# A change to a kernel

A Trainium2 kernel in Tile. Each change is traced through the code before it is run; then its result is given, and at the end why.

## The inputs

From the reference program:

~~~python
D_MODEL = 1024
BATCH = 1
SEQ = 256
DEPTH = 2
ATT_HEADS = 8
ATT_HEAD_DIM = 64
ATT_WIDTH = ATT_HEADS * ATT_HEAD_DIM
POOL_GROUPS = 4
POOL_GROUP_DIM = 64
POOL_WIDTH = POOL_GROUPS * POOL_GROUP_DIM
POOL_WINDOWS = (2, 4, 8, 16)
HGRN_HEADS = 4
HGRN_KEY_DIM = 64
HGRN_VAL_DIM = 64
HGRN_WIDTH = HGRN_HEADS * HGRN_KEY_DIM
MIX_WIDTH = ATT_WIDTH + POOL_WIDTH + HGRN_HEADS * HGRN_VAL_DIM
DILATED_GROUPS = ((128, 1), (512, 4), (2048, 16))
NUM_BUCKETS = 32
MAX_DISTANCE = 1024
HGRN_CHUNK = 64
D_FF = 2816
IN_SPLITS = (ATT_WIDTH, ATT_WIDTH, ATT_WIDTH, POOL_WIDTH,
             HGRN_WIDTH, HGRN_HEADS * HGRN_VAL_DIM, HGRN_WIDTH, HGRN_WIDTH,
             HGRN_HEADS * HGRN_VAL_DIM)
IN_COLS = sum(IN_SPLITS)
EPS = 1e-6
NEG = -1e30
kernel_name = "hybrid_dilated_pool_hgrn2_encoder"
_drawn_inputs = setup_inputs
def setup_inputs(seed: int = 0) -> dict:
    key = jax.random.key(seed)
    ks = jax.random.split(key, 20)
    nrm = lambda k, shape, sc: jax.random.normal(k, shape, jnp.float32) * sc
    return {
        "x": nrm(ks[0], (BATCH, SEQ, D_MODEL), 1.0),
        "ffn1_norm": 1.0 + nrm(ks[1], (DEPTH, D_MODEL), 0.1),
        "ffn1_w_gate": nrm(ks[2], (DEPTH, D_MODEL, D_FF), D_MODEL ** -0.5),
        "ffn1_w_up": nrm(ks[3], (DEPTH, D_MODEL, D_FF), D_MODEL ** -0.5),
        "ffn1_w_down": nrm(ks[4], (DEPTH, D_FF, D_MODEL), D_FF ** -0.5),
        "mix_norm": 1.0 + nrm(ks[5], (DEPTH, D_MODEL), 0.1),
        "w_in": nrm(ks[6], (DEPTH, D_MODEL, IN_COLS), D_MODEL ** -0.5),
        "q_norm": 1.0 + nrm(ks[7], (DEPTH, ATT_HEADS, ATT_HEAD_DIM), 0.1),
        "k_norm": 1.0 + nrm(ks[8], (DEPTH, ATT_HEADS, ATT_HEAD_DIM), 0.1),
        "rel_bias": nrm(ks[9], (NUM_BUCKETS, ATT_HEADS), 0.5),
        "pool_w": nrm(ks[10], (DEPTH, POOL_GROUPS, POOL_GROUP_DIM, POOL_GROUP_DIM), POOL_GROUP_DIM ** -0.5),
        "pool_scale": 1.0 + nrm(ks[11], (DEPTH, POOL_WIDTH), 0.1),
        "hgrn_lb_logits": nrm(ks[12], (2, DEPTH, HGRN_WIDTH), 1.0),
        "hgrn_norm": 1.0 + nrm(ks[13], (DEPTH, HGRN_VAL_DIM), 0.1),
        "w_out": nrm(ks[14], (DEPTH, MIX_WIDTH, D_MODEL), MIX_WIDTH ** -0.5),
        "ffn2_norm": 1.0 + nrm(ks[15], (DEPTH, D_MODEL), 0.1),
        "ffn2_w_gate": nrm(ks[16], (DEPTH, D_MODEL, D_FF), D_MODEL ** -0.5),
        "ffn2_w_up": nrm(ks[17], (DEPTH, D_MODEL, D_FF), D_MODEL ** -0.5),
        "ffn2_w_down": nrm(ks[18], (DEPTH, D_FF, D_MODEL), D_FF ** -0.5),
    }
def setup_inputs(seed=0):
    import zlib
    import numpy as np
    out = dict(_drawn_inputs(seed))
    spreads = {}
    factors = {'q_norm': 4.349, 'k_norm': 4.621}
    for name, (base, spread) in spreads.items():
        noise = np.random.default_rng([zlib.crc32(name.encode()), seed]).standard_normal(out[name].shape)
        drawn = base * np.exp(spread * noise) if base else spread * noise
        out[name] = __import__('jax').numpy.asarray(drawn.astype(out[name].dtype))
    for name, factor in factors.items():
        out[name] = (out[name] * factor).astype(out[name].dtype)
    return out
~~~

## The kernel

This version passes the check below.

~~~python
from contextlib import ExitStack
import numpy as np
import concourse.bass as bass
import concourse.tile as tile
from concourse import mybir
F32 = mybir.dt.float32
F32R = mybir.dt.float32r
U8 = mybir.dt.uint8
AF = mybir.ActivationFunctionType
ALU = mybir.AluOpType
PSUM = bass.MemoryType.PSUM
DRAM = bass.MemoryType.DRAM
P = 128
D = 1024
T = 256
KC = D // P
DFF = 2816
NB = DFF // 256
DEPTH = 2
EPS = 1e-6
NEG = -1e30
LEVELS = (1, 2, 4, 8, 16, 32, 64)
C_GAIN = 0
C_QG = 48
C_KG = 56
C_PS = 64
C_HN = 68
C_LB = 70
C_PW = 78
N_PRM = C_PW + 512
K_ID = 0
K_BO = 128
K_NSEL = 256
K_EPS = 257
K_ONE = 258
K_CNT = 260
N_CST = K_CNT + 512
HALF = 1024
IN_NAMES = ("hq", "zp", "q0", "q1", "k0", "k1", "hi", "v0", "v1", "hg")
TOKEN_MAJOR = ("hi", "v0", "v1")
LOOK = 4
FFN_HALVES = 6 * NB
IN_HALVES = 24
OUT_HALVES = 8
N_HALVES = DEPTH * (2 * FFN_HALVES + IN_HALVES + OUT_HALVES)
class Trunk:
    def __init__(self, ctx, tc, x_in, wall, prm_in, rel_in, cst_in, cst2_in, msk_in, y_out):
        self.tc, self.nc = tc, tc.nc
        self.wall, self.y_out = wall, y_out
        nc = self.nc
        pool = lambda name, bufs=1, **k: ctx.enter_context(tc.tile_pool(name=name, bufs=bufs, **k))
        self.cp = pool("const")
        self.stg = pool("stage", 4)
        self.whl = pool("whl", LOOK + 1)
        self.xp = pool("xp")
        self.wk = pool("wk", 2)
        self.mx = pool("mx")
        self.pg = pool("pg", 4, space=PSUM)
        self.py = pool("py", 4, space=PSUM)
        self.dr = pool("dr", space=DRAM)
        self.stage_t, self.split_t = {}, {}
        self.n_dma = 0
        self.n_split = 0
        self.cur = 0
        self.x = self.cp.tile([P, KC, T], F32, name="x")
        self.prm = self.cp.tile([P, N_PRM], F32, name="prm")
        self.cst = self.cp.tile([P, N_CST], F32, name="cst")
        self.msk = self.cp.tile([P, len(LEVELS), P], U8, name="msk")
        self.ones = self.cp.tile([P, P], F32, name="ones")
        self.bias = self.cp.tile([P, 2, 8, T], F32, name="bias")
        self.reset = self.cp.tile([P, 16, 64], F32, name="reset")
        self.lbc = self.cp.tile([P, 3, 4], F32, name="lbc")
        self.qgs = self.cp.tile([P, 8], F32, name="qgs")
        xr = x_in.rearrange("p (k t) -> p k t", k=KC)
        for j in range(4):
            nc.sync.dma_start(self.x[:, 2 * j:2 * j + 2, :], xr[:, 2 * j:2 * j + 2, :])
        nc.scalar.dma_start(self.prm, prm_in)
        nc.scalar.dma_start(self.cst, cst_in)
        self.feed_dma(0)
        self.ident = self.cst[:, K_ID:K_ID + P]
        self.bones = self.cst[:, K_BO:K_BO + P]
        self.eps = self.cst[:, K_EPS:K_EPS + 1]
        self.one = self.cst[:, K_ONE:K_ONE + 1]
        nc.vector.memset(self.ones, 1.0)
        self.rel_in, self.cst2_in, self.msk_in = rel_in, cst2_in, msk_in
    def feed_dma(self, upto):
        nc = self.nc
        while self.n_dma <= min(upto, N_HALVES - 1):
            t = self.stg.tile([P, HALF], F32, tag="stage", name="stage")
            nc.sync.dma_start(t, self.wall[self.n_dma])
            self.stage_t[self.n_dma] = t
            self.n_dma += 1
    def feed_split(self, upto):
        nc = self.nc
        while self.n_split <= min(upto, N_HALVES - 1):
            i = self.n_split
            self.feed_dma(i)
            st = self.stage_t.pop(i)
            hi = self.whl.tile([P, HALF], F32R, tag="hi", name="whi")
            lo = self.whl.tile([P, HALF], F32R, tag="lo", name="wlo")
            nc.scalar.activation(hi, st, AF.Copy)
            nc.vector.tensor_tensor(lo, st, hi.bitcast(F32), op=ALU.subtract)
            self.split_t[i] = (hi, lo)
            self.n_split += 1
    def ahead(self, i):
        self.feed_dma(i + LOOK + 4)
        self.feed_split(i + LOOK)
    def mm3(self, out, wh, wl, ah, al, start, stop):
        nc = self.nc
        nc.tensor.matmul(out, lhsT=wh, rhs=ah, start=start, stop=False, skip_group_check=True)
        nc.tensor.matmul(out, lhsT=wh, rhs=al, start=False, stop=False, skip_group_check=True)
        nc.tensor.matmul(out, lhsT=wl, rhs=ah, start=False, stop=stop, skip_group_check=True)
    def half(self, i, n):
        hi, lo = self.split_t[i]
        v = lambda t: t.rearrange("p (k c) -> p k c", k=n)
        return v(hi), v(lo)
    def proj_pair(self, i0, accs, mid=None):
        self.ahead(i0)
        ws = [self.half(i0 + n, KC) for n in range(4)]
        order = [(kc, n) for kc in range(4) for n in range(4)] + [(kc, n) for n in range(4) for kc in range(4, KC)]
        for kc, n in order:
            if (kc, n) == (KC - 1, 1) and mid is not None:
                mid()
            wh, wl = ws[n]
            self.mm3(accs[n // 2][:, n % 2, :], wh[:, kc, :], wl[:, kc, :], self.xh[:, kc, :], self.xl[:, kc, :],
                     start=(kc == 0 and n % 2 == 0), stop=(kc == KC - 1 and n % 2 == 1))
    def proj_half(self, i, acc, c):
        self.ahead(i)
        wh, wl = self.half(i, KC)
        for kc in range(KC):
            self.mm3(acc[:, c, :], wh[:, kc, :], wl[:, kc, :], self.xh[:, kc, :], self.xl[:, kc, :],
                     start=(kc == 0 and c == 0), stop=(kc == KC - 1 and c == 1))
    def tok_half(self, i, acc, c):
        self.ahead(i)
        wh, wl = self.half(i, 4)
        for tt in range(2):
            for kk in range(4):
                k = 4 * c + kk
                self.mm3(acc[:, tt, :], self.xh[:, k, tt * P:tt * P + P], self.xl[:, k, tt * P:tt * P + P],
                         wh[:, kk, :], wl[:, kk, :], start=(k == 0 and tt == 0), stop=(k == KC - 1 and tt == 1))
    def down(self, i, ys, ah, al, first, last, post=None):
        for c in range(KC):
            if c % 4 == 0:
                self.ahead(i + c // 4)
                wh, wl = self.half(i + c // 4, 2)
            s = slice(c % 4 * P, c % 4 * P + P)
            for f in range(2):
                self.mm3(ys[c // 2][:, c % 2, :], wh[:, f, s], wl[:, f, s], ah[:, f, :], al[:, f, :],
                         start=(first and c % 2 == 0 and f == 0), stop=(last and f == 1 and c % 2 == 1))
            if post is not None and c % 2 == 1:
                post(c // 2)
    def t2(self, name, dt=F32):
        return self.wk.tile([P, 2, T], dt, tag="t2", name=name, bufs=8)
    def new_xt(self):
        self.xh = self.xp.tile([P, KC, T], F32R, tag="xh", name="xh", bufs=2)
        self.xl = self.xp.tile([P, KC, T], F32R, tag="xl", name="xl", bufs=2)
        self.sf = self.wk.tile([P, T], F32, tag="sf", name="sf", bufs=1)
    def norm_pair(self, stage, j):
        nc = self.nc
        for k in (2 * j, 2 * j + 1):
            g = self.prm[:, C_GAIN + stage * 8 + k:C_GAIN + stage * 8 + k + 1]
            nc.scalar.activation(self.xh[:, k, :], self.x[:, k, :], AF.Copy, scale=g)
            nc.vector.scalar_tensor_tensor(self.xl[:, k, :], self.x[:, k, :], g, self.xh[:, k, :].bitcast(F32),
                                           op0=ALU.mult, op1=ALU.subtract)
        sq = self.t2("sq")
        nc.scalar.activation(sq, self.x[:, 2 * j:2 * j + 2, :], AF.Square)
        if j == 3 and stage % 3 != 2:
            self.tables = self.tc.keep_in_program_order(
                nc.scalar.preload_act_table_set("natural_log_exp_and_others"))
        if j == 0:
            nc.gpsimd.tensor_tensor(self.sf, sq[:, 0, :], sq[:, 1, :], op=ALU.add)
        else:
            nc.gpsimd.tensor_tensor(sq[:, 0, :], sq[:, 0, :], sq[:, 1, :], op=ALU.add)
            nc.gpsimd.tensor_tensor(self.sf, self.sf, sq[:, 0, :], op=ALU.add)
    def rms(self, cols=False):
        nc = self.nc
        n = 2 * T if cols else T
        ps = self.pg.tile([P, 512], F32, tag="g", name="ssq")
        nc.tensor.matmul(ps[:, 0:T], lhsT=self.ones, rhs=self.sf, start=True, stop=not cols, skip_group_check=True)
        if cols:
            for tt in range(2):
                nc.tensor.matmul(ps[:, T + tt * P:T + tt * P + P], lhsT=self.sf[:, tt * P:tt * P + P], rhs=self.ones,
                                 start=False, stop=(tt == 1), skip_group_check=True)
        r = self.wk.tile([P, 512], F32, tag="r", name="r", bufs=1)
        with self.tc.issue_after(self.tables.ins):
            nc.scalar.activation(r[:, 0:n], ps[:, 0:n], AF.Ln, scale=1.0 / D, bias=self.eps)
        nc.scalar.activation(r[:, 0:n], r[:, 0:n], AF.Exp, scale=-0.5)
        self.r = r
    def rb(self):
        return self.r[:, None, 0:T].to_broadcast([P, 2, T])
    def ffn(self, stage, post):
        nc = self.nc
        i0 = self.cur
        seq = []
        for b in range(NB):
            seq += [("g", b), ("u", b)]
            if b:
                seq.append(("d", b - 1))
        seq.append(("d", NB - 1))
        idx = {s: i0 + 2 * n for n, s in enumerate(seq)}
        hs = {}
        ys = None
        for b in range(NB):
            if b == 4 and stage == 0:
                self.setup()
            ga = self.pg.tile([P, 2, T], F32, tag="g", name="ga")
            ua = self.pg.tile([P, 2, T], F32, tag="g", name="ua")
            if b == 0:
                self.proj_pair(idx["g", 0], (ga, ua), mid=self.rms)
            else:
                for c in range(2):
                    self.proj_half(idx["g", b] + c, ga, c)
                for c in range(2):
                    self.proj_half(idx["u", b] + c, ua, c)
            g2 = self.t2("g2")
            u2 = self.t2("u2")
            hh = self.t2("hh", F32R)
            hl = self.t2("hl", F32R)
            nc.vector.tensor_tensor(g2, ga, self.rb(), op=ALU.mult)
            nc.scalar.activation(g2, g2, AF.Silu)
            nc.vector.tensor_tensor(u2, ua, self.rb(), op=ALU.mult)
            nc.vector.tensor_tensor(u2, u2, g2, op=ALU.mult)
            nc.scalar.activation(hh, u2, AF.Copy)
            nc.vector.tensor_tensor(hl, u2, hh.bitcast(F32), op=ALU.subtract)
            hs[b] = (hh, hl)
            if b == 0:
                ys = [self.py.tile([P, 2, T], F32, tag="y", name="ya") for _ in range(4)]
            else:
                self.down(idx["d", b - 1], ys, *hs[b - 1], first=(b == 1), last=False)
        nxt = self.xt_hook(stage)
        def fin(j):
            nc.vector.scalar_tensor_tensor(self.x[:, 2 * j:2 * j + 2, :],
                                           ys[j], 0.5,
                                           self.x[:, 2 * j:2 * j + 2, :], op0=ALU.mult, op1=ALU.add)
            post(j)
        nxt()
        self.down(idx["d", NB - 1], ys, *hs[NB - 1], first=False, last=True, post=fin)
        self.cur = i0 + FFN_HALVES
    def xt_hook(self, stage):
        return self.new_xt if stage < 5 else (lambda: None)
    def out_pair(self, j):
        nc = self.nc
        yr = self.y_out.rearrange("p (k t) -> p k t", k=KC)
        nc.sync.dma_start(yr[:, 2 * j:2 * j + 2, :], self.x[:, 2 * j:2 * j + 2, :])
    def setup(self):
        nc = self.nc
        cst2 = self.mx.tile([32, 1024], F32, tag="dw", name="cst2", bufs=2)
        rel = self.mx.tile([32, 8], F32, tag="rel", name="rel")
        nc.gpsimd.dma_start(cst2, self.cst2_in)
        nc.gpsimd.dma_start(rel, self.rel_in)
        mskf = self.mx.tile([P, len(LEVELS), P], F32, tag="Kp", name="mskf", bufs=2)
        nc.gpsimd.dma_start(mskf, self.msk_in.rearrange("p (l c) -> p l c", c=P))
        nc.vector.tensor_copy(self.msk, mskf)
        ps = self.pg.tile([P, 512], F32, tag="g", name="bps")
        nc.tensor.matmul(ps[0:8, :], lhsT=rel, rhs=cst2[:, 0:512], start=True, stop=True)
        brow = self.mx.tile([8, 512], F32, tag="dw", name="brow", bufs=2)
        nc.vector.tensor_tensor(brow, ps[0:8, :], cst2[0:8, 512:1024], op=ALU.add)
        dr = self.dr.tile([8, 512], F32, name="drow")
        nc.gpsimd.dma_start(dr, brow)
        skew = self.dr.tile([P, 8, 512], F32, name="skew")
        a, b = dr[:, :], skew[:, :, :]
        nc.gpsimd.dma_start(skew, bass.AP(tensor=a.tensor, offset=a.offset, ap=[[0, P], [512, 8], [1, 512]]))
        for qt in range(2):
            src = bass.AP(tensor=b.tensor, offset=b.offset + 255 - 128 * qt, ap=[[8 * 512 - 1, P], [512, 8], [1, 256]])
            nc.gpsimd.dma_start(self.bias[:, qt], src)
        nc.vector.memset(self.reset, 1.0)
        nc.vector.memset(self.reset[:, :, 0:1], 0.0)
        nc.vector.tensor_scalar(self.qgs, self.prm[:, C_QG:C_QG + 8], 0.125, None, op0=ALU.mult)
    def lower_bounds(self):
        nc = self.nc
        l0 = self.prm[:, C_LB:C_LB + 4]
        l1 = self.prm[:, C_LB + 4:C_LB + 8]
        tl = lambda n: self.mx.tile([P, 4], F32, tag="lb" + n, name="lb" + n)
        m, e0, e1, s, lb, z = (tl(n) for n in ("m", "e0", "e1", "s", "lb", "z"))
        nc.vector.tensor_tensor(m, l0, l1, op=ALU.max)
        nc.vector.tensor_tensor(e0, l0, m, op=ALU.subtract)
        nc.vector.tensor_tensor(e1, l1, m, op=ALU.subtract)
        with self.tc.issue_after(self.tables.ins):
            nc.scalar.activation(e0, e0, AF.Exp)
            nc.scalar.activation(e1, e1, AF.Exp)
        nc.vector.tensor_tensor(s, e0, e1, op=ALU.add)
        nc.vector.reciprocal(s, s)
        nc.vector.tensor_tensor(e0, e0, s, op=ALU.mult)
        nc.vector.tensor_tensor(e1, e1, s, op=ALU.mult)
        nc.vector.tensor_tensor(lb, e0, e1, op=ALU.add)
        nc.vector.tensor_tensor(lb, lb, e0, op=ALU.subtract)
        nc.vector.tensor_scalar(e1, lb, -1.0, 1.0, op0=ALU.mult, op1=ALU.add)
        for n, v in ((0, lb), (1, e1)):
            nc.vector.tensor_scalar(z, v, 0.0, NEG, op0=ALU.is_le, op1=ALU.mult)
            nc.vector.tensor_scalar(v, v, 2.0 ** -40, None, op0=ALU.max)
            nc.scalar.activation(v, v, AF.Ln)
            nc.vector.tensor_tensor(self.lbc[:, n, :], v, z, op=ALU.add)
        nc.vector.tensor_tensor(self.lbc[:, 2, :], self.lbc[:, 1, :], self.lbc[:, 0, :], op=ALU.subtract)
    def mixer(self, l):
        nc = self.nc
        mx, pg, py = self.mx, self.pg, self.py
        i0 = self.cur
        o0 = i0 + IN_HALVES
        V = {}
        def tl(tag, shape, dt=F32, **k):
            return mx.tile(shape, dt, tag=tag, name=tag, **k)
        def bank(name):
            return pg.tile([P, 2, T], F32, tag="g", name=name)
        def gates_evac(ga, gb):
            fl = V["fl"] = tl("dw", [P, 4, T], bufs=2)
            nc.vector.tensor_tensor(fl[:, 0:2, :], ga, self.rb(), op=ALU.mult)
            nc.vector.tensor_tensor(fl[:, 2:4, :], gb, self.rb(), op=ALU.mult)
        def gates_a():
            fl = V["fl"]
            ta = V["ta"] = tl("dw", [P, 4, T], bufs=2)
            nc.scalar.activation(ta, fl, AF.Abs)
            nc.scalar.activation(ta, ta, AF.Exp, scale=-1.0)
            nc.scalar.activation(ta, ta, AF.Ln, bias=self.one)
            nc.vector.scalar_tensor_tensor(ta, fl, 0.0, ta, op0=ALU.min, op1=ALU.subtract)
        def gates_b():
            fl, ls = V["fl"], V["ta"]
            k = V["k"] = tl("k", [P, 4, T])
            nc.vector.tensor_tensor(k, ls, fl, op=ALU.subtract)
            if l == 0:
                nc.scalar.activation(k, k, AF.Exp)
                V["gl"] = ls
            else:
                tb = tl("Qp", [P, 4, T], bufs=2)
                for h in range(4):
                    nc.scalar.activation(k[:, h, :], k[:, h, :], AF.Exp, bias=self.lbc[:, 1, h:h + 1])
                    nc.scalar.activation(tb[:, h, :], ls[:, h, :], AF.Abs, bias=self.lbc[:, 2, h:h + 1])
                nc.scalar.activation(tb, tb, AF.Exp, scale=-1.0)
                nc.scalar.activation(tb, tb, AF.Ln, bias=self.one)
                for h in range(4):
                    nc.vector.tensor_scalar(ls[:, h, :], ls[:, h, :], self.lbc[:, 1, h:h + 1], self.lbc[:, 0, h:h + 1],
                                            op0=ALU.add, op1=ALU.max)
                nc.vector.tensor_tensor(ls, ls, tb, op=ALU.add)
                V["gl"] = ls
        def scan():
            S = V["S"] = tl("S", [P, 16, 64])
            Y = V["Y"] = tl("Y", [P, 16, 64])
            fl = lambda t: t.rearrange("p a b -> p (a b)")
            nc.vector.tensor_tensor_scan(fl(S), fl(self.reset), fl(V["gl"]), initial=0.0, op0=ALU.mult, op1=ALU.add)
            nc.vector.scalar_tensor_tensor(fl(Y), fl(V["gl"]), self.cst[:, K_NSEL:K_NSEL + 1], fl(S),
                                           op0=ALU.mult, op1=ALU.add)
            tot = S[:, :, 63].rearrange("p (h s) -> p h s", s=4)
            for nm in ("o64", "o128"):
                V[nm] = tl(nm, [P, 4, 4])
                nc.vector.memset(V[nm], 0.0)
            nc.vector.tensor_scalar(V["o64"][:, :, 0::2], tot[:, :, 0::2], -1.0, None, op0=ALU.mult)
            nc.vector.tensor_scalar(V["o128"][:, :, 1], tot[:, :, 1], -1.0, None, op0=ALU.mult)
            nc.vector.scalar_tensor_tensor(V["o128"][:, :, 0], tot[:, :, 0], -1.0, tot[:, :, 1],
                                           op0=ALU.mult, op1=ALU.subtract)
            nc.vector.tensor_copy(V["o128"][:, :, 3], tot[:, :, 2])
        def hq_evac(acc):
            q = V["q"] = tl("q", [P, 4, T])
            r = self.r[0:64, None, 0:T].to_broadcast([64, 2, T])
            r2 = self.r[64:128, None, 0:T].to_broadcast([64, 2, T])
            nc.vector.tensor_tensor(q[0:64, 0:4:2, :], acc[0:64], r, op=ALU.mult)
            nc.vector.tensor_tensor(q[64:128, 1:4:2, :], acc[64:128], r2, op=ALU.mult)
            nc.scalar.activation(q[64:128, 0:4:2, :], q[0:64, 0:4:2, :], AF.Copy)
            nc.scalar.activation(q[0:64, 1:4:2, :], q[64:128, 1:4:2, :], AF.Copy)
        def lev_w(m):
            S, Y = V["S"], V["Y"]
            W = V["W", m] = tl("dw", [P, 4, T], bufs=2)
            wf = W.rearrange("p h t -> p (h t)")
            if m >= 64:
                off = V["o64" if m == 64 else "o128"].rearrange("p h s -> p (h s)")
                nc.vector.tensor_tensor(wf.rearrange("p (a b) -> p a b", b=64), Y,
                                        off[:, :, None].to_broadcast([P, 16, 64]), op=ALU.add)
            else:
                v = lambda t: t.rearrange("p a b -> p (a b)").rearrange("p (n c) -> p n c", c=2 * m)
                nc.vector.tensor_tensor(wf.rearrange("p (n c) -> p n c", c=2 * m), v(Y),
                                        v(S)[:, :, m - 1:m].to_broadcast([P, 512 // m, 2 * m]), op=ALU.subtract)
            w2 = wf.rearrange("p (n c) -> p n c", c=2 * m)
            nc.scalar.activation(w2[:, :, 0:m], w2[:, :, 0:m], AF.Exp, scale=-1.0)
            nc.scalar.activation(w2[:, :, m:2 * m], w2[:, :, m:2 * m], AF.Exp)
        def lev_qk(m):
            q, k, W = V["q"], V["k"], V["W", m]
            v = lambda t: t.rearrange("p h t -> p (h t)").rearrange("p (n c) -> p n c", c=2 * m)
            if m == 128:
                R = V["R"] = tl("Qp", [P, 4, T], bufs=2)
                nc.gpsimd.tensor_tensor(v(R)[0:64, :, m:], v(q)[0:64, :, m:], v(W)[0:64, :, m:], op=ALU.mult)
                nc.gpsimd.tensor_tensor(v(R)[64:128, :, :m], v(q)[64:128, :, :m], v(W)[64:128, :, :m], op=ALU.mult)
                nc.vector.tensor_tensor(v(R)[0:64, :, :m], v(k)[0:64, :, :m], v(W)[0:64, :, :m], op=ALU.mult)
                nc.vector.tensor_tensor(v(R)[64:128, :, m:], v(k)[64:128, :, m:], v(W)[64:128, :, m:], op=ALU.mult)
                return
            Q = V["Q", m] = tl("Qp", [P, 4, T], bufs=2)
            K = V["K", m] = tl("Kp", [P, 4, T], bufs=2)
            nc.gpsimd.memset(v(K)[0:64, :, m:], 0.0)
            nc.gpsimd.memset(v(K)[64:128, :, :m], 0.0)
            nc.gpsimd.tensor_tensor(Q, q, W, op=ALU.mult)
            nc.vector.tensor_tensor(v(K)[0:64, :, :m], v(k)[0:64, :, :m], v(W)[0:64, :, :m], op=ALU.mult)
            nc.vector.tensor_tensor(v(K)[64:128, :, m:], v(k)[64:128, :, m:], v(W)[64:128, :, m:], op=ALU.mult)
        def lev_mm(m):
            ps = V["ps", m] = [py.tile([P, 4, P], F32, tag="y", name="lev") for _ in range(2)]
            for hb in range(8):
                h, b = divmod(hb, 2)
                s = slice(b * P, b * P + P)
                o = slice((1 - b) * P, (1 - b) * P + P)
                if m == 128:
                    p = slice(0, 64) if b == 0 else slice(64, 128)
                    a, c = V["R"][p, h, s], V["R"][p, h, o]
                elif m == 0:
                    a, c = V["k"][:, h, s], V["q"][:, h, s]
                else:
                    a, c = V["K", m][:, h, s], V["Q", m][:, h, s]
                n = b * 4 + h if m == 128 else hb
                nc.tensor.matmul(ps[n // 4][:, n % 4, :], lhsT=a, rhs=c, start=(n % 4 == 0), stop=(n % 4 == 3),
                                 skip_group_check=True)
        def lev_put(m):
            for n, ps in enumerate(V["ps", m]):
                s = slice(4 * n, 4 * n + 4)
                if m == 0:
                    if n == 0:
                        V["Ad"] = tl("Ad", [P, 8, P])
                    nc.scalar.activation(V["Ad"][:, s], ps, AF.Copy)
                elif m == 128:
                    if n == 0:
                        V["Ao"] = tl("Kp", [P, 8, P], bufs=2)
                    nc.scalar.activation(V["Ao"][:, s], ps, AF.Copy)
                else:
                    mk = self.msk[:, LEVELS.index(m), None, :].to_broadcast([P, 4, P])
                    nc.vector.copy_predicated(V["Ad"][:, s], mk, ps)
        def rec_mm():
            ops = V["ops"] = bank("ops")
            vh = V["vh"]
            for hp in range(2):
                for e in range(2):
                    h = 2 * hp + e
                    for tb in range(2):
                        for n, sb in enumerate((tb, 1 - tb)):
                            A = V["Ad"][:, 2 * h + tb, :] if sb == tb else V["Ao"][:, 4 * sb + h, :]
                            nc.tensor.matmul(ops[e * 64:e * 64 + 64, hp, tb * P:tb * P + P],
                                             lhsT=vh[:, sb, h * 64:h * 64 + 64], rhs=A,
                                             start=(hp == 0 and tb == 0 and n == 0),
                                             stop=(hp == 1 and tb == 1 and n == 1), skip_group_check=True)
        def head_rs(sq, tag):
            ps = pg.tile([P, 512], F32, tag="g", name="hss")
            nc.tensor.matmul(ps, lhsT=self.bones, rhs=sq.rearrange("p a t -> p (a t)"), start=True, stop=True)
            rs = self.t2(tag)
            rf = rs.rearrange("p a t -> p (a t)")
            nc.scalar.activation(rf, ps, AF.Ln, scale=1.0 / 64, bias=self.eps)
            nc.scalar.activation(rf, rf, AF.Exp, scale=-0.5)
            return rs
        def rec_norm():
            ops = V["ops"]
            sq = self.t2("sq")
            nc.scalar.activation(sq, ops, AF.Square)
            rs = head_rs(sq, "rrs")
            nc.vector.tensor_tensor(rs, rs, ops, op=ALU.mult)
            nc.vector.scalar_tensor_tensor(rs, rs, self.prm[:, C_HN + l:C_HN + l + 1], V["hg"],
                                           op0=ALU.mult, op1=ALU.mult)
            nc.scalar.activation(self.yh[:, 2:4, :], rs, AF.Copy)
            nc.vector.tensor_tensor(self.yl[:, 2:4, :], rs, self.yh[:, 2:4, :].bitcast(F32), op=ALU.subtract)
        def hg_evac(acc):
            hg = V["hg"] = tl("hg", [P, 2, T])
            t = self.t2("hgt")
            nc.vector.tensor_tensor(hg, acc, self.rb(), op=ALU.mult)
            nc.scalar.activation(t, hg, AF.Abs)
            nc.scalar.activation(t, t, AF.Exp, scale=-1.0)
            nc.scalar.activation(t, t, AF.Ln, bias=self.one)
            nc.vector.scalar_tensor_tensor(t, hg, 0.0, t, op0=ALU.min, op1=ALU.subtract)
            nc.scalar.activation(t, t, AF.Exp)
            nc.vector.tensor_tensor(hg, hg, t, op=ALU.mult)
        def qk_evac(which, j, acc):
            if "z" + which not in V:
                V["z" + which] = tl("z" + which, [P, 4, T])
            z = V["z" + which]
            nc.vector.tensor_tensor(z[:, 2 * j:2 * j + 2, :], acc, self.rb(), op=ALU.mult)
            sq = V["sq" + which, j] = self.t2("sq")
            nc.scalar.activation(sq, z[:, 2 * j:2 * j + 2, :], AF.Square)
        def qk_norm(which, j):
            z = V["z" + which]
            rs = head_rs(V["sq" + which, j], "qrs")
            for n in range(2):
                t = 2 * j + n
                g = self.qgs[:, 4 * l + t:4 * l + t + 1] if which == "q" else self.prm[:, C_KG + 4 * l + t:C_KG + 4 * l + t + 1]
                nc.vector.scalar_tensor_tensor(z[:, t, :], z[:, t, :], g, rs[:, n, :], op0=ALU.mult, op1=ALU.mult)
        def tok_evac(dst, col, acc):
            for tt in range(2):
                nc.scalar.activation(dst[:, tt, col:col + T], acc[:, tt, :], AF.Copy,
                                     scale=self.r[:, T + tt * P:T + tt * P + 1])
        def att_scores(h):
            j, e = divmod(h, 2)
            p = slice(e * 64, e * 64 + 64)
            sc = bank("sc")
            for qt in range(2):
                nc.tensor.matmul(sc[:, qt, :], lhsT=V["zq"][p, j, qt * P:qt * P + P], rhs=V["zk"][p, j, :],
                                 start=(qt == 0), stop=(qt == 1), skip_group_check=True)
            pt = V["P", h] = self.t2("P")
            st = V["st", h] = tl("st", [P, 8], bufs=3)
            for qt in range(2):
                nc.vector.tensor_tensor_reduce(pt[:, qt, :], sc[:, qt, :], self.bias[:, qt, h, :], scale=1.0,
                                               scalar=-3.0e38, op0=ALU.add, op1=ALU.max, accum_out=st[:, qt:qt + 1])
            nc.vector.tensor_scalar(st[:, 2:4], st[:, 0:2], -1.0, None, op0=ALU.mult)
            for qt in range(2):
                nc.scalar.activation(pt[:, qt, :], pt[:, qt, :], AF.Exp, bias=st[:, 2 + qt:3 + qt],
                                     accum_out=st[:, 4 + qt:5 + qt])
            nc.vector.reciprocal(st[:, 6:8], st[:, 4:6])
            for qt in range(2):
                nc.vector.tensor_scalar(pt[:, qt, :], pt[:, qt, :], st[:, 6 + qt:7 + qt], None, op0=ALU.mult)
        def att_tr(h):
            pt = V["P", h]
            tp = bank("tp")
            for kt in range(2):
                for qt in range(2):
                    nc.tensor.transpose(tp[:, kt, qt * P:qt * P + P], pt[:, qt, kt * P:kt * P + P], self.ident)
            pT = V["PT", h] = self.t2("PT")
            nc.scalar.activation(pT, tp, AF.Copy)
        def att_pv(hp):
            va = V["va"]
            if hp % 2 == 0:
                V["pv"] = bank("pv")
            pv = V["pv"]
            for kt in range(2):
                for e in range(2):
                    h = 2 * hp + e
                    nc.tensor.matmul(pv[e * 64:e * 64 + 64, hp % 2, :], lhsT=va[:, kt, h * 64:h * 64 + 64],
                                     rhs=V["PT", h][:, kt, :], start=(kt == 0 and hp % 2 == 0),
                                     stop=(kt == 1 and hp % 2 == 1), skip_group_check=True)
            if hp % 2 == 1:
                s = slice(4 + hp - 1, 4 + hp + 1)
                nc.scalar.activation(self.yh[:, s, :], pv, AF.Copy)
                nc.vector.tensor_tensor(self.yl[:, s, :], pv, self.yh[:, s, :].bitcast(F32), op=ALU.subtract)
        def zp_evac(acc):
            u = V["u"] = tl("u", [P, 2, T + 32])
            nc.gpsimd.memset(u[:, :, 0:16], 0.0)
            nc.gpsimd.memset(u[:, :, T + 16:T + 32], 0.0)
            nc.vector.tensor_tensor(u[:, :, 16:16 + T], acc, self.rb(), op=ALU.mult)
        def pool_sums():
            u = V["u"]
            s2 = tl("Kp", [P, 2, T + 32], bufs=2)
            s4 = tl("Kp", [P, 2, T + 32], bufs=2)
            s8 = tl("Qp", [P, T + 32], bufs=2)
            add = lambda o, a, b: nc.gpsimd.tensor_tensor(o, a, b, op=ALU.add)
            add(s2[:, :, 1:T + 32], u[:, :, 0:T + 31], u[:, :, 1:T + 32])
            add(s4[:, :, 2:T + 30], s2[:, :, 1:T + 29], s2[:, :, 3:T + 31])
            add(s8[:, 4:T + 28], s4[:, 1, 2:T + 26], s4[:, 1, 6:T + 30])
            add(s4[64:128, 1, 16:16 + T], s8[64:128, 12:12 + T], s8[64:128, 20:20 + T])
            nc.gpsimd.tensor_copy(s4[0:64, 1, 16:16 + T], s8[0:64, 16:16 + T])
            nc.gpsimd.tensor_copy(s4[0:64, 0, 16:16 + T], s2[0:64, 0, 16:16 + T])
            cnt = self.cst[:, K_CNT:K_CNT + 512].rearrange("p (a t) -> p a t", a=2)
            pm = V["pm"] = tl("pm", [P, 2, T])
            nc.gpsimd.tensor_tensor(pm, s4[:, :, 16:16 + T], cnt, op=ALU.mult)
            nc.gpsimd.tensor_tensor(pm, pm, u[:, :, 16:16 + T], op=ALU.subtract)
        def pool_out():
            ps = bank("pps")
            for n in range(2):
                c = C_PW + (2 * l + n) * P
                nc.tensor.matmul(ps[:, n, :], lhsT=self.prm[:, c:c + P], rhs=V["pm"][:, n, :], start=(n == 0),
                                 stop=(n == 1), skip_group_check=True)
            for n in range(2):
                sc = self.prm[:, C_PS + 2 * l + n:C_PS + 2 * l + n + 1]
                nc.scalar.activation(self.yh[:, n, :], ps[:, n, :], AF.Copy, scale=sc)
                nc.vector.scalar_tensor_tensor(self.yl[:, n, :], ps[:, n, :], sc, self.yh[:, n, :].bitcast(F32),
                                               op0=ALU.mult, op1=ALU.subtract)
        ga, gb = bank("ga"), bank("gb")
        self.proj_pair(i0, (ga, gb), mid=lambda: self.rms(cols=True))
        gates_evac(ga, gb)
        if l == 0:
            self.lower_bounds()
        V["va"] = tl("va", [P, 2, 512])
        V["vh"] = tl("vh", [P, 2, T])
        ev = {
            "hq": hq_evac, "zp": zp_evac, "hg": hg_evac,
            "q0": lambda a: qk_evac("q", 0, a), "q1": lambda a: qk_evac("q", 1, a),
            "k0": lambda a: qk_evac("k", 0, a), "k1": lambda a: qk_evac("k", 1, a),
            "hi": lambda a: tok_evac(V["vh"], 0, a),
            "v0": lambda a: tok_evac(V["va"], 0, a), "v1": lambda a: tok_evac(V["va"], T, a),
        }
        plan = self.plan(dict(
            ga=gates_a, gb=gates_b, scan=scan, w=lev_w, qk=lev_qk, mm=lev_mm, put=lev_put, sums=pool_sums,
            qn=lambda w, j: qk_norm(w, j), sc=att_scores, tr=att_tr, pv=att_pv))
        for n, nm in enumerate(IN_NAMES):
            acc = bank(nm)
            for c in range(2):
                one = self.tok_half if nm in TOKEN_MAJOR else self.proj_half
                one(i0 + 4 + 2 * n + c, acc, c)
                if c == 1:
                    ev[nm](acc)
                for f in plan.get(2 * n + c, ()):
                    f()
        self.yh = self.xp.tile([P, KC, T], F32R, tag="xh", name="yh", bufs=2)
        self.yl = self.xp.tile([P, KC, T], F32R, tag="xl", name="yl", bufs=2)
        pool_out()
        for f in plan.get("tail", ()):
            f()
        ys = [py.tile([P, 2, T], F32, tag="y", name="wo") for _ in range(4)]
        rec_mm()
        self.down(o0, ys, self.yh[:, 0:2], self.yl[:, 0:2], first=True, last=False)
        rec_norm()
        self.down(o0 + 2, ys, self.yh[:, 4:6], self.yl[:, 4:6], first=False, last=False)
        self.down(o0 + 4, ys, self.yh[:, 6:8], self.yl[:, 6:8], first=False, last=False)
        yh, yl = self.yh, self.yl
        self.new_xt2 = None
        def fin(j):
            nc.vector.scalar_tensor_tensor(self.x[:, 2 * j:2 * j + 2, :],
                                           ys[j], 1.0,
                                           self.x[:, 2 * j:2 * j + 2, :], op0=ALU.mult, op1=ALU.add)
            self.norm_pair(3 * l + 2, j)
        self.new_xt()
        self.down(o0 + 6, ys, yh[:, 2:4], yl[:, 2:4], first=False, last=True, post=fin)
        self.cur = o0 + OUT_HALVES
    def plan(self, f):
        def lev(m):
            def g():
                f["w"](m)
                f["qk"](m)
            return g
        c = lambda k, *a: (lambda: f[k](*a))
        return {
            1: [c("ga")],
            2: [c("gb")],
            3: [c("scan"), c("sums")],
            4: [lev(1)],
            5: [c("mm", 0), c("put", 0)],
            6: [lev(2), c("qn", "q", 0)],
            7: [c("mm", 1), c("put", 1)],
            8: [lev(4), c("qn", "q", 1)],
            9: [c("mm", 2), c("put", 2)],
            10: [lev(8), c("qn", "k", 0)],
            11: [c("mm", 4), c("put", 4)],
            12: [lev(16), c("qn", "k", 1)],
            13: [c("mm", 8), c("put", 8)],
            14: [lev(32), c("sc", 0)],
            15: [c("mm", 16), c("put", 16), c("sc", 1)],
            16: [lev(64), c("tr", 0), c("sc", 2)],
            17: [c("mm", 32), c("put", 32), c("tr", 1), c("sc", 3)],
            18: [lev(128), c("pv", 0) if False else c("tr", 2)] if False else [lev(128)],
            19: [c("mm", 64), c("put", 64)],
            "tail": [c("mm", 128), c("put", 128)] + [c("pv", 0), c("tr", 2), c("sc", 4), c("tr", 3), c("sc", 5),
                     c("pv", 1), c("tr", 4), c("sc", 6), c("tr", 5), c("sc", 7), c("pv", 2), c("tr", 6), c("tr", 7),
                     c("pv", 3)],
        }
    def body(self):
        nc = self.nc
        self.new_xt()
        for j in range(4):
            self.norm_pair(0, j)
        for l in range(DEPTH):
            self.ffn(3 * l, lambda j, l=l: self.norm_pair(3 * l + 1, j))
            self.mixer(l)
            if l + 1 < DEPTH:
                self.ffn(3 * l + 2, lambda j, l=l: self.norm_pair(3 * l + 3, j))
            else:
                self.ffn(3 * l + 2, self.out_pair)
def trunk_kernel(tc, *aps):
    with ExitStack() as ctx:
        ctx.enter_context(tc.manual_schedule(engines={mybir.EngineType.SP}))
        Trunk(ctx, tc, *aps).body()
def _cols(w):
    n = w.shape[1] // P
    return w.reshape(KC, P, n, P).transpose(2, 1, 0, 3).reshape(n, P, HALF)
def _toks(w):
    n = w.shape[1] // 256
    return w.reshape(2, 4, P, n, 256).transpose(3, 0, 2, 1, 4).reshape(2 * n, P, HALF)
def _rows(w):
    n = w.shape[0] // 256
    return w.reshape(n, 2, P, 2, 512).transpose(0, 3, 2, 1, 4).reshape(2 * n, P, HALF)
def _in_order():
    a = np.arange
    part = lambda o: a(o, o + 256)
    ff, fb = part(2304), part(2560)
    gates = np.concatenate([np.concatenate([ff[64 * h:64 * h + 64], fb[64 * h:64 * h + 64]]) for h in range(4)])
    cols = dict(q0=part(0), q1=part(256), k0=part(512), k1=part(768), v0=part(1024), v1=part(1280), zp=part(1536),
                hq=part(1792), hi=part(2048), hg=part(2816))
    return [("gates", gates)] + [(n, cols[n]) for n in IN_NAMES]
def _out_order():
    a = np.arange
    return np.concatenate([a(512, 768), a(0, 512), a(768, 1024)])
def _pack(inp):
    wall = np.empty((N_HALVES, P, HALF), np.float32)
    n = 0
    def put(a):
        nonlocal n
        wall[n:n + len(a)] = a
        n += len(a)
    for l in range(DEPTH):
        for part in ("ffn1", "mix", "ffn2"):
            if part == "mix":
                for nm, cols in _in_order():
                    put((_toks if nm in TOKEN_MAJOR else _cols)(inp["w_in"][l][:, cols]))
                put(_rows(inp["w_out"][l][_out_order()]))
                continue
            g, u = _cols(inp[part + "_w_gate"][l]), _cols(inp[part + "_w_up"][l])
            d = _rows(inp[part + "_w_down"][l])
            for b in range(NB):
                put(g[2 * b:2 * b + 2])
                put(u[2 * b:2 * b + 2])
                if b:
                    put(d[2 * b - 2:2 * b])
            put(d[2 * NB - 2:])
    prm = np.zeros((P, N_PRM), np.float32)
    for l in range(DEPTH):
        for s, nm in enumerate(("ffn1_norm", "mix_norm", "ffn2_norm")):
            c = C_GAIN + (3 * l + s) * 8
            prm[:, c:c + 8] = inp[nm][l].reshape(8, P).T
        prm[:, C_QG + 4 * l:C_QG + 4 * l + 4] = inp["q_norm"][l].reshape(4, P).T
        prm[:, C_KG + 4 * l:C_KG + 4 * l + 4] = inp["k_norm"][l].reshape(4, P).T
        prm[:, C_PS + 2 * l:C_PS + 2 * l + 2] = inp["pool_scale"][l].reshape(2, P).T
        prm[0:64, C_HN + l] = inp["hgrn_norm"][l]
        prm[64:128, C_HN + l] = inp["hgrn_norm"][l]
        for h in range(4):
            prm[0:64, C_LB + 4 * l + h] = inp["hgrn_lb_logits"][0, l, 64 * h:64 * h + 64]
            prm[64:128, C_LB + 4 * l + h] = inp["hgrn_lb_logits"][1, l, 64 * h:64 * h + 64]
        for n_ in range(2):
            c = C_PW + (2 * l + n_) * P
            prm[0:64, c:c + 64] = inp["pool_w"][l, 2 * n_]
            prm[64:128, c + 64:c + 128] = inp["pool_w"][l, 2 * n_ + 1]
    x = np.ascontiguousarray(inp["x"][0].T.reshape(KC, P, T).transpose(1, 0, 2).reshape(P, KC * T))
    return x, wall, prm
def _constants():
    cst = np.zeros((P, N_CST), np.float32)
    cst[:, K_ID:K_ID + P] = np.eye(P)
    cst[0:64, K_BO:K_BO + 64] = 1.0
    cst[64:128, K_BO + 64:K_BO + 128] = 1.0
    cst[64:128, K_NSEL] = -1.0
    cst[:, K_EPS] = EPS
    cst[:, K_ONE] = 1.0
    t = np.arange(T)
    for g, win in enumerate((2, 4, 8, 16)):
        n = np.clip(t + win - win // 2, 0, T) - np.clip(t - win // 2, 0, T)
        j, e = divmod(g, 2)
        cst[e * 64:e * 64 + 64, K_CNT + j * T:K_CNT + (j + 1) * T] = np.float32(1.0) / n.astype(np.float32)
    rel = np.arange(511) - 255
    n = np.abs(rel)
    large = 8 + (np.log(np.maximum(n, 1) / 8.0) / np.log(128.0) * 8).astype(np.int64)
    buck = np.where(rel > 0, 16, 0) + np.where(n < 8, n, np.minimum(large, 15))
    cnt = (n <= 64).astype(int) + (rel % 4 == 0) + (rel % 16 == 0)
    cst2 = np.zeros((32, 1024), np.float32)
    cst2[buck, np.arange(511)] = 1.0
    cst2[:8, 512:1023] = np.where(cnt > 0, np.log(np.maximum(cnt, 1)), NEG)
    s, t = np.arange(P)[:, None], np.arange(P)[None, :]
    msk = np.stack([((s // (2 * m) == t // (2 * m)) & (s // m != t // m)) for m in LEVELS], 1)
    return cst, cst2, msk.astype(np.float32).reshape(P, len(LEVELS) * P)
def kernel(**inputs):
    import concourse.bacc as bacc
    from concourse.bass_utils import run_bass_kernel_spmd
    inp = {k: np.asarray(v) for k, v in inputs.items()}
    x, wall, prm = _pack(inp)
    cst, cst2, msk = _constants()
    arrays = dict(x_t=x, w_all=wall, params=prm, rel=np.ascontiguousarray(inp["rel_bias"]), cst=cst, cst2=cst2, msk=msk)
    nc = bacc.Bacc("TRN2", target_bir_lowering=False, num_devices=1)
    args = [nc.dram_tensor(n, a.shape, mybir.dt.from_np(a.dtype), kind="ExternalInput").ap() for n, a in arrays.items()]
    args.append(nc.dram_tensor("y_t", (P, KC * T), F32, kind="ExternalOutput").ap())
    with tile.TileContext(nc) as tc:
        trunk_kernel(tc, *args)
    r = run_bass_kernel_spmd(nc, [arrays], core_ids=[0])
    y = r.results[0]["y_t"].reshape(P, KC, T).transpose(2, 1, 0).reshape(1, T, D)
    return np.ascontiguousarray(y)
~~~

## The check

Each version is built for the chip and then run in the instruction-level simulator with its race detector on. The run must end, and the outputs must be finite and agree with the reference within bounds. A version can fail by a data race, a semaphore race, a deadlock, NaN or inf, wrong values, a read of memory that it has not written, or a refusal by the build. The simulator fills memory that was never written with NaN and refuses most reads of bytes that still belong to an earlier tile. Tile gives a tile its slot at its first write; tiles of one tag take their slots in the order in which the code first writes them, while other ready work may be reordered; a deadlock over slots is found when the kernel is built.

## Change 1, to the kernel above

~~~diff
--- before.py
+++ after.py
@@ -30,10 +30,7 @@
 N_PRM = C_PW + 512
 K_ID = 0
 K_BO = 128
-K_NSEL = 256
-K_EPS = 257
-K_ONE = 258
-K_CNT = 260
+K_CNT = 256
 N_CST = K_CNT + 512
 HALF = 1024
 IN_NAMES = ("hq", "zp", "q0", "q1", "k0", "k1", "hi", "v0", "v1", "hg")
@@ -72,22 +69,29 @@
         self.lbc = self.cp.tile([P, 3, 4], F32, name="lbc")
         self.qgs = self.cp.tile([P, 8], F32, name="qgs")
         xr = x_in.rearrange("p (k t) -> p k t", k=KC)
+        nc.scalar.dma_start(self.prm[:, 0:C_PW], prm_in[:, 0:C_PW])
+        self.feed_dma(0, pieces=2)
         for j in range(4):
             nc.sync.dma_start(self.x[:, 2 * j:2 * j + 2, :], xr[:, 2 * j:2 * j + 2, :])
-        nc.scalar.dma_start(self.prm, prm_in)
-        nc.scalar.dma_start(self.cst, cst_in)
-        self.feed_dma(0)
+        self.feed_dma(2)
+        self.prm_in, self.cst_in = prm_in, cst_in
         self.ident = self.cst[:, K_ID:K_ID + P]
         self.bones = self.cst[:, K_BO:K_BO + P]
-        self.eps = self.cst[:, K_EPS:K_EPS + 1]
-        self.one = self.cst[:, K_ONE:K_ONE + 1]
+        cols = self.cp.tile([P, 4], F32, name="cols")
+        self.eps, self.one, self.nsel = (cols[:, n:n + 1] for n in range(3))
+        nc.vector.memset(self.eps, EPS)
+        nc.vector.memset(self.one, 1.0)
+        nc.vector.memset(self.nsel[0:64], 0.0)
+        nc.vector.memset(self.nsel[64:128], -1.0)
         nc.vector.memset(self.ones, 1.0)
         self.rel_in, self.cst2_in, self.msk_in = rel_in, cst2_in, msk_in
-    def feed_dma(self, upto):
+    def feed_dma(self, upto, pieces=1):
         nc = self.nc
         while self.n_dma <= min(upto, N_HALVES - 1):
             t = self.stg.tile([P, HALF], F32, tag="stage", name="stage")
-            nc.sync.dma_start(t, self.wall[self.n_dma])
+            w = HALF // pieces
+            for q in range(pieces):
+                nc.sync.dma_start(t[:, q * w:q * w + w], self.wall[self.n_dma][:, q * w:q * w + w])
             self.stage_t[self.n_dma] = t
             self.n_dma += 1
     def feed_split(self, upto):
@@ -98,8 +102,10 @@
             st = self.stage_t.pop(i)
             hi = self.whl.tile([P, HALF], F32R, tag="hi", name="whi")
             lo = self.whl.tile([P, HALF], F32R, tag="lo", name="wlo")
-            nc.scalar.activation(hi, st, AF.Copy)
-            nc.vector.tensor_tensor(lo, st, hi.bitcast(F32), op=ALU.subtract)
+            w = HALF if i else HALF // 2
+            for q in range(0, HALF, w):
+                nc.scalar.activation(hi[:, q:q + w], st[:, q:q + w], AF.Copy)
+                nc.vector.tensor_tensor(lo[:, q:q + w], st[:, q:q + w], hi[:, q:q + w].bitcast(F32), op=ALU.subtract)
             self.split_t[i] = (hi, lo)
             self.n_split += 1
     def ahead(self, i):
@@ -205,12 +211,14 @@
                 self.setup()
             ga = self.pg.tile([P, 2, T], F32, tag="g", name="ga")
             ua = self.pg.tile([P, 2, T], F32, tag="g", name="ua")
-            if b == 0:
+            if b == 0 and stage > 0:
                 self.proj_pair(idx["g", 0], (ga, ua), mid=self.rms)
             else:
                 for c in range(2):
                     self.proj_half(idx["g", b] + c, ga, c)
                 for c in range(2):
+                    if b == 0 and c == 1:
+                        self.rms()
                     self.proj_half(idx["u", b] + c, ua, c)
             g2 = self.t2("g2")
             u2 = self.t2("u2")
@@ -244,6 +252,8 @@
         nc.sync.dma_start(yr[:, 2 * j:2 * j + 2, :], self.x[:, 2 * j:2 * j + 2, :])
     def setup(self):
         nc = self.nc
+        nc.gpsimd.dma_start(self.cst, self.cst_in)
+        nc.gpsimd.dma_start(self.prm[:, C_PW:], self.prm_in[:, C_PW:])
         cst2 = self.mx.tile([32, 1024], F32, tag="dw", name="cst2", bufs=2)
         rel = self.mx.tile([32, 8], F32, tag="rel", name="rel")
         nc.gpsimd.dma_start(cst2, self.cst2_in)
@@ -336,7 +346,7 @@
             Y = V["Y"] = tl("Y", [P, 16, 64])
             fl = lambda t: t.rearrange("p a b -> p (a b)")
             nc.vector.tensor_tensor_scan(fl(S), fl(self.reset), fl(V["gl"]), initial=0.0, op0=ALU.mult, op1=ALU.add)
-            nc.vector.scalar_tensor_tensor(fl(Y), fl(V["gl"]), self.cst[:, K_NSEL:K_NSEL + 1], fl(S),
+            nc.vector.scalar_tensor_tensor(fl(Y), fl(V["gl"]), self.nsel, fl(S),
                                            op0=ALU.mult, op1=ALU.add)
             tot = S[:, :, 63].rearrange("p (h s) -> p h s", s=4)
             for nm in ("o64", "o128"):
@@ -631,6 +641,7 @@
     def body(self):
         nc = self.nc
         self.new_xt()
+        self.feed_split(0)
         for j in range(4):
             self.norm_pair(0, j)
         for l in range(DEPTH):
@@ -710,9 +721,6 @@
     cst[:, K_ID:K_ID + P] = np.eye(P)
     cst[0:64, K_BO:K_BO + 64] = 1.0
     cst[64:128, K_BO + 64:K_BO + 128] = 1.0
-    cst[64:128, K_NSEL] = -1.0
-    cst[:, K_EPS] = EPS
-    cst[:, K_ONE] = 1.0
     t = np.arange(T)
     for g, win in enumerate((2, 4, 8, 16)):
         n = np.clip(t + win - win // 2, 0, T) - np.clip(t - win // 2, 0, T)
~~~

### Trace

1. The diff, hunk by hunk.
 - Constants: `K_NSEL`, `K_EPS`, `K_ONE` go, `K_CNT` becomes 256, so `N_CST` goes from 772 to 768.
 - `__init__`: prm columns 0:78 load on the scalar queue. Weight half 0 loads in two pieces before x, and halves 1 and 2 after it. The cst load leaves. A new tile `cols` [P, 4] is memset on VectorE.
 - `feed_dma`: `pieces` column slices per stage tile.
 - `feed_split`: half 0 is split in two 512-column parts.
 - `ffn`: stage 0, b = 0 uses `proj_half`, with `rms` before the last u half.
 - `setup`: loads cst and prm[:, 78:] on gpsimd.
 - `scan`: reads `self.nsel`.
 - `body`: `feed_split(0)` before the norms.
 - `_constants`: three column writes removed.

2. Constants layout. K_ID covers 0:128, K_BO 128:256, K_CNT 256:768. Do any leftover names remain? `K_EPS` and `K_ONE` were used only in `__init__` and `_constants`, and `K_NSEL` only in `scan` and `_constants`; all of those uses are edited. `cst_in` takes its shape from the array, (128, 768), which equals the tile shape. Closed.

3. `cols`. `self.eps, self.one, self.nsel = (cols[:, n:n + 1] for n in range(3))` yields three [128, 1] views. Who writes each before its first read? eps and one are memset over all 128 partitions. nsel gets 0.0 on 0:64 and -1.0 on 64:128, the values the host array held. Column 3 is never written and no view reaches it. Reads are ACTIVATE biases (`self.eps`, `self.one`) and the pointer scalar of `scalar_tensor_tensor`; a [P, 1] fp32 operand is what the Trainium skill's VectorE page calls a legal scalar operand. Memsets of fp32 at starts 0 and 64 in SBUF are ordinary. All three writes are traced in `__init__`, ahead of any reader, so Tile draws the RAW edges.

4. Space. Const: x 8192, prm 2360, cst 3088, msk 896, ones 512, bias 16384, reset 4096, lbc 48, qgs 32, which is 35608. Stage 16384, whl 40960, xp 32768, wk 19456. mx: dw 8192, rel 32, Kp 8192, Qp 8192, lb 96, k/S/Y 12288, offsets 128, q 4096, Ad 4096, hg 2048, zq/zk 8192, st 96, u 2304, pm 2048, va 4096, vh 2048, which is 66144. The total before is 211320 of about 212,800 bytes, so the growth matters. After: cst loses 16 bytes and cols adds 16. With rounding to 32, cst goes 3104 to 3072 and cols takes 32; with rounding to 128, cst goes 3200 to 3072 and cols takes 128. Each way the total does not rise.

5. Late cst and prm loads. Which reads come before `setup()`? `setup` runs in stage 0 at b = 4. `self.ident` and `self.bones` are only views made earlier; their readers are `att_tr` and `head_rs`, and the K_CNT columns are read in `pool_sums`, all inside `mixer`, which is traced after `ffn(0)`. prm[:, 78:] is read only by `pool_out`, at C_PW + (2l+n)·128, also in the mixer. Earlier prm readers: gains 0:48, C_QG 48:56 in `setup` itself, the C_LB reads ending at 70 + 8 = 78, plus C_KG, C_PS, C_HN below 70. The first DMA covers 0:78 exactly and the second 78:590. They do not overlap. Every late reader follows its DMA in the trace, so its semaphore wait is generated.

6. `feed_dma(0, pieces=2)`: w = 512; the DMAs write t[:, 0:512] and t[:, 512:1024], from the same columns of `wall[0]`. Could a reader see the second part before it lands? `feed_split` reads st[:, 0:512] and st[:, 512:1024], each depending on its writer. The Trainium skill's DMA page says completion is not FIFO per issuing engine, but these reads rest on each DMA's own tracked completion, not on issue order. Every other half has pieces = 1, w = 1024, hence the old transfer.

7. `feed_split` for i = 0: w = 512, q = 0 and 512. hi part written by ScalarE, then lo = st − hi on VectorE, slice by slice; together they fill 1024 columns. For i ≥ 1, w = 1024 and one trip covers all. The bitcast of a slice has the same form as `self.xh[:, k, :].bitcast(F32)`. Matmuls reading `wh[:, kc, :]` depend on whichever part holds the column. Closed.

8. Slots and SP order: does the new order form a cycle? SP is kept in program order: half 0 (two DMAs), four x loads, halves 1 and 2, then `ahead(0)` asks for up to 8. Stage has 4 slots: half 3 takes the last, half 4 needs half 0 split, which needs only the first two DMAs and the whl slot 0. Half 5 needs split 1, and so on. No x load stands behind a slot wait. `whl` has 5 slots: splits 0 to 4 fill them; `proj_half(1)` calls `feed_split(5)`, which needs half 0's matmuls, traced just before and needing only xh, xl and split 0. A middle trip: `proj_half(3)` asks for split 7, which needs half 2's matmuls, already traced ahead of it. The last block of stage 0 is unaltered. No cycle appears.

9. `rms` in the else branch. The guard is `b == 0 and c == 1`; b = 0 enters there only at stage 0, so it runs once, before the last u half, and `self.r` exists before `self.rb()`. `self.tables` was set in `norm_pair(0, 3)`, since 0 % 3 ≠ 2. sf is complete from the four norm_pair calls. PSUM tag g: ga first written by half 0, ua by half 2, ssq by `rms`; three of four banks, in creation order.

10. Accumulation flags. ga: start at c = 0, kc = 0; stop at c = 1, kc = 7; ua alike. ssq's `start=True` between the two u halves clears bits of its own bank only: the Trainium skill's PSUM page limits the zero region to the bank of the output. Thus ua's c = 1 columns still have clear bits from ua's own start, and overwrite. Values are those of `proj_pair` with another order of products.

11. ScalarE neighbours: the Copy of split 0 moves ahead of the norm Copies, and the Ln stays behind the table preload through `issue_after`. The Copy reads no data of the norms.

12. Weighing: no fault was followed to a failure. The riskiest new access is the mixer's read of cst and prm[:, 78:], loaded late; it is closed by the two `nc.gpsimd.dma_start` lines at the head of `setup`, traced before any mixer line. The slight space margin is closed by cst shrinking as much as cols grows. The forecast is a pass.

Verdict before the run: it passes the check (chance of passing: 93 in 100).

### Result

The version passed the check.

## Why change 1 passed

A near version read memory that it had not written, or went out of bounds:

~~~text
RuntimeError: Attempt to read data for sbuf tensor cst_85 (id: 8) accessed memory that's uninitialized
~~~

From that version to this one:

~~~diff
--- before.py
+++ after.py
@@ -31,8 +31,5 @@
 K_ID = 0
 K_BO = 128
-K_NSEL = 256
-K_EPS = 257
-K_ONE = 258
-K_CNT = 260
+K_CNT = 256
 N_CST = K_CNT + 512
 HALF = 1024
@@ -81,6 +78,10 @@
         self.ident = self.cst[:, K_ID:K_ID + P]
         self.bones = self.cst[:, K_BO:K_BO + P]
-        self.eps = self.cst[:, K_EPS:K_EPS + 1]
-        self.one = self.cst[:, K_ONE:K_ONE + 1]
+        cols = self.cp.tile([P, 4], F32, name="cols")
+        self.eps, self.one, self.nsel = (cols[:, n:n + 1] for n in range(3))
+        nc.vector.memset(self.eps, EPS)
+        nc.vector.memset(self.one, 1.0)
+        nc.vector.memset(self.nsel[0:64], 0.0)
+        nc.vector.memset(self.nsel[64:128], -1.0)
         nc.vector.memset(self.ones, 1.0)
         self.rel_in, self.cst2_in, self.msk_in = rel_in, cst2_in, msk_in
@@ -346,5 +347,5 @@
             fl = lambda t: t.rearrange("p a b -> p (a b)")
             nc.vector.tensor_tensor_scan(fl(S), fl(self.reset), fl(V["gl"]), initial=0.0, op0=ALU.mult, op1=ALU.add)
-            nc.vector.scalar_tensor_tensor(fl(Y), fl(V["gl"]), self.cst[:, K_NSEL:K_NSEL + 1], fl(S),
+            nc.vector.scalar_tensor_tensor(fl(Y), fl(V["gl"]), self.nsel, fl(S),
                                            op0=ALU.mult, op1=ALU.add)
             tot = S[:, :, 63].rearrange("p (h s) -> p h s", s=4)
@@ -721,7 +722,4 @@
     cst[0:64, K_BO:K_BO + 64] = 1.0
     cst[64:128, K_BO + 64:K_BO + 128] = 1.0
-    cst[64:128, K_NSEL] = -1.0
-    cst[:, K_EPS] = EPS
-    cst[:, K_ONE] = 1.0
     t = np.arange(T)
     for g, win in enumerate((2, 4, 8, 16)):
~~~

The fragile place is the first `rms()` of stage 0, run at `b == 0`, before the last up half. Its Ln reads `bias=self.eps`. This change moves the `cst` load into `setup`, which the code calls only when `b == 4 and stage == 0`. An epsilon kept in `cst` would therefore be read before its DMA is traced, and Tile makes a read wait only for writes traced before it.

What keeps it right is `nc.vector.memset(self.eps, EPS)` on the new tile `cols`, traced in `__init__`. The near version lacks those lines: there `self.eps` is still `self.cst[:, K_EPS:K_EPS + 1]`. Its message names `cst_85` as read while uninitialized. It does not name the reader; the Ln in `rms()` is likely, because it is the only use of a `cst` column traced before `setup`. The uses of `self.one`, the `K_NSEL` column, `self.ident`, `self.bones` and the `K_CNT` columns lie in `mixer`, after `setup`.

In the kernel before the change the same slice was safe because `nc.scalar.dma_start(self.cst, cst_in)` stood in `__init__`. The rule, bytes written before they are read, comes from the check's statement and the message.

On a chip. No chip run of this version is shown, and a pass in the simulator leaves that open.

The trace in hindsight. Step 3 decided it: it asks who writes `eps`, `one` and `nsel` before the first read and closes on the memsets in `__init__`. Step 5 covers the remaining `cst` and `prm` readers. Step 12 names the mixer's reads as riskiest, while the near version's message fits the earlier `rms()` read, already closed in step 3. The sums recount: 211320 of about 212,800 bytes before the change, with `cst` down 16 bytes and `cols` up 16. What step 3 calls "All three writes" are four memsets on three columns, all in `__init__`. The pass settles, for the checker, the doubts of steps 4 and 8 on space and slots.

To carry over. When a load of a constants tile is moved later, list every slice of that tile, aliases such as `self.eps` included, and check that the first traced read of each comes after the new place of the load or that the slice has another writer.
